# A change to a kernel

A Trainium2 kernel in raw Bass. Each change is traced through the code before it is run; then its result is given, and at the end why.

## The inputs

From the reference program:

~~~python
D_MODEL = 1024
BATCH = 1
SEQ = 512
DEPTH = 2
GRID_W = 64
CTX_LEN = 256
HEAD_DIM = 64
ROPE_BASE = 10000.0
EPS = 1e-6
NEG_INF = -1e30
ATTN_SCALE = HEAD_DIM ** -0.5
Q_BLOCK = 128
CHUNK = 128
A_GROUPS = 4
A_GROUP_DIM = 128
A_WIDTH = A_GROUPS * A_GROUP_DIM
B_HEADS = 4
B_QK_WIDTH = 2 * B_HEADS * HEAD_DIM
B_V_DIM = 2 * HEAD_DIM
B_V_WIDTH = B_HEADS * B_V_DIM
KV_START = 2 * A_WIDTH + B_QK_WIDTH
EVEN_IN = 2 * A_WIDTH + 2 * B_QK_WIDTH + B_V_WIDTH
EVEN_OUT = A_WIDTH + B_V_WIDTH
C_HEADS = 16
C_KV_HEADS = 4
C_GROUP = C_HEADS // C_KV_HEADS
WINDOW = 128
C_Q_WIDTH = C_HEADS * HEAD_DIM
C_KV_WIDTH = C_KV_HEADS * HEAD_DIM
C_IN = C_Q_WIDTH + 2 * C_KV_WIDTH
FFN_HIDDEN = ((8 * D_MODEL + 3 * 256 - 1) // (3 * 256)) * 256
N_EVEN = (DEPTH + 1) // 2
N_ODD = DEPTH // 2
N_MIXERS = 2
EXPAND = 2
D_INNER = EXPAND * D_MODEL
HG_HEAD_DIM = 128
HG_HEADS = D_INNER // HG_HEAD_DIM
HG_CHUNK = 32
N_HG_LAYERS = (DEPTH + 1) // 2
MLA_NOPE_DIM = 128
MLA_ROPE_DIM = 64
def setup_inputs(seed=0):
    out = dict(first_inputs(seed))
    for name, value in second_inputs(seed + 1).items():
        if name != "x":
            out[name + "_2"] = value
    return out
def setup_inputs(seed=0):
    import zlib
    import numpy as np
    out = dict(_drawn_inputs(seed))
    spreads = {}
    factors = {'norm1_g': 8.0,
     'norm2_g': 6.494,
     'sgu_b': 3.498,
     'diff_lq1': 200.0,
     'diff_lk1': 4.092,
     'diff_lq2': 4.177,
     'diff_subln_g': 8.0,
     'odd_sink': 8.0,
     'final_g': 2.7,
     'mla_qa_norm_2': 3.384,
     'ada_b_2': 3.043}
    for name, (base, spread) in spreads.items():
        noise = np.random.default_rng([zlib.crc32(name.encode()), seed]).standard_normal(out[name].shape)
        drawn = base * np.exp(spread * noise) if base else spread * noise
        out[name] = __import__('jax').numpy.asarray(drawn.astype(out[name].dtype))
    for name, factor in factors.items():
        out[name] = (out[name] * factor).astype(out[name].dtype)
    return out
~~~

## The kernel

This version passes the check below. Parts that the changes do not touch are left out, as marked.

~~~python
from contextlib import ExitStack
import math
import concourse.bass as bass
from concourse import mybir
F32 = mybir.dt.float32
F32R = mybir.dt.float32r
U8 = mybir.dt.uint8
BF16 = mybir.dt.bfloat16
ALU = mybir.AluOpType
ACT = mybir.ActivationFunctionType
AX_X = mybir.AxisListType.X
P = 128
D = 1024
DC = D // P
LAT, CTX = 512, 256
T = LAT + CTX
NT = T // P
QT = LAT // P
HID = 2816
HC = HID // P
EPS = 1e-6
HEAD = 64
SCALE = HEAD ** -0.5
LAM_INIT = 0.8 - 0.6 * math.exp(0.0)
HEADS = 16
MLA_SCALE = (128 + 64) ** -0.5
# ... lines 27 to 45 left out
PLAN_A = [("even_out", 2, 4), ("ffn_in0", 11, 4), ("ffn_out0", 2, 12),
          ("odd", 1, 12), ("odd_out", 2, 4), ("ffn_in1", 11, 4), ("ffn_out1", 2, 12),
          ("hg_out", 2, 8), ("mla_low", 1, 4), ("mla", 8, 4), ("mla_out", 2, 8)]
PLAN_B = [("even", 4, 5), ("hg", 16, 5)]
# ... lines 50 to 56 left out
    at, out = 0, {}
# ... lines 58 to 64 left out
COUNT = {name: (iters, per) for name, iters, per in PLAN_A + PLAN_B}
MOD = {}
for _l in range(2):
    for _i, _name in enumerate(("sh1", "sc1", "g1", "sh2", "sc2", "g2")):
        MOD[_name, _l] = 48 * _l + 8 * _i
    for _i, _name in enumerate(("sh", "sc", "gt")):
        MOD[_name, _l] = 96 + 24 * _l + 8 * _i
def build(nc, streamA, streamB, streamC, x_in, ctx2_in, smalls_in, consts_in, lvl_in, sgu_in, out):
    with ExitStack() as ctx:
# ... lines 74 to 76 left out
        def sem(name):
            if name not in sems:
                sems[name] = ctx.enter_context(nc.semaphore(name))
            return sems[name]
# ... lines 81 to 90 left out
        sq = sb("sq", [P, 2, T])
        rstd = sb("rstd", [P, T])
        consts = sb("consts", [P, N_CONST])
        smalls = sb("smalls", [P, N_SMALL])
        mod = sb("mod", [P, 144, 2])
        coef = sb("coef", [P, DC, 2])
# ... lines 97 to 102 left out
        gsq = sb("gsq", [P, DC, 2])
        FREE = 24832
        arena, arena_r = both("arena", [P, FREE])
        ps = ctx.enter_context(nc.psum_tensor("ps", [P, 8, 512], F32))
# ... lines 107 to 109 left out
        def SM(name):
            return smalls[:, SMALL[name][0]:SMALL[name][1]]
        ident, ones = C("ident"), C("ones")
# ... lines 113 to 163 left out
        E = dict(cat=tk(DC, T), u=tk(T), q=tk(T), k=tk(T), vT=tk(T), vvT=tk(T), vtok=tk(NT, P), vvtok=tk(NT, P),
# ... lines 165 to 186 left out
        H = dict(og=tk(HEADS // 2, T), S=tk(2, T), ql=tk(2, T), kl=tk(4, T))
        og_low_at = 16 * T
        H.update(vT=tk(T), A=rstd[:].rearrange("p (n c) -> p n c", c=P))
        HP = [dict(q=tk(T), z=tk(T), P=tk(2, T), k=tk(2, T), v=tk(NT, P)) for _ in range(2)]
# ... lines 191 to 217 left out
        SPLIT = [0, 1, 2, 3, 4, 5, 7]
# ... lines 219 to 226 left out
        FREE_AT, STATS_AT = {}, {}
# ... lines 228 to 237 left out
        def root_done(n):
            return n + 2 if n > 5 else n + 1
# ... lines 240 to 260 left out
        inv = st[:, 32:32 + NT]
        both_inv = st[:, 40:40 + 2 * QT]
        final_sq = sg[:, 0, 0:LAT]
# ... lines 264 to 266 left out
        def rstd_ps(t):
            return psf[:, 6 * 512 + t.start:6 * 512 + t.stop]
# ... lines 269 to 374 left out
        def _(pool):
# ... lines 376 to 415 left out
            pool.wait_ge(sem("hg_o"), HEADS)
# ... lines 417 to 419 left out
            pool.wait_ge(sem("ml_pl"), 8 * HEADS)
            split_A("mla_out")
        @block.tensor
        def _(pe):
# ... lines 424 to 449 left out
            def norm_stats(n):
                width = NORMS[n][4]
                cols = stat_cols(n)
                if n in SUMMED:
                    pe.wait_ge(sem("sq_added"), ADDED[n] + DC - 2)
# ... lines 455 to 463 left out
                    mm.then_inc(sem("stat_done"), 1)
                else:
                    for c in range(DC):
                        pe.wait_ge(sem("sq_ready"), SQ_AT[n] + c + 1)
                        for t in range(width // P):
                            mm = nc.tensor.matmul(cols[:, t:t + 1], sq[:, c % 2, t * P:(t + 1) * P], ones[:, 0:1],
                                                  start=c == 0 and t == 0, stop=c == DC - 1, skip_group_check=True)
                        mm.then_inc(sem("stat_done"), 1)
                pe.wait_ge(sem("rstd_ready"), root_done(n))
                for t in range(width // P):
                    mm = nc.tensor.transpose(rstd_ps(slice(t * P, (t + 1) * P)), inv[:, t:t + 1].broadcast_to([P, P]), ident)
                mm.then_inc(sem("rstd_spread"), 1)
            def context_stats():
# ... lines 477 to 490 stand in the diff
                for i, total in enumerate((final_sq, rstd)):
                    for t in range(QT):
                        nc.tensor.matmul(ps[:, 5, 2 * t + i:2 * t + i + 1], total[:, t * P:(t + 1) * P], ones[:, 0:1],
                                         start=i == 0 and t == 0, stop=False, skip_group_check=True)
            def both_squares(c):
                pe.wait_ge(sem("sq_ready"), SQ_AT[5] + c + 1)
                for t in range(QT):
                    mm = nc.tensor.matmul(ps[:, 5, 2 * t:2 * t + 2], sq[:, c % 2, t * P:(t + 1) * P], gsq[:, c, :], start=False,
                                          stop=c == DC - 1, skip_group_check=True)
                if c == DC - 1:
                    mm.then_inc(sem("stat_done"), 1)
            def both_spread():
                pe.wait_ge(sem("rstd_ready"), root_done(5))
                for t in range(QT):
                    mm = nc.tensor.transpose(rstd_ps(slice(t * P, (t + 1) * P)), both_inv[:, t:t + 1].broadcast_to([P, P]), ident)
                mm.then_inc(sem("rstd_spread"), 1)
            def final_spread():
# ... lines 508 to 510 left out
                mm.then_inc(sem("rstd_spread"), 1)
# ... lines 512 to 527 left out
            def ada_fold(group, bank, col, buf=0):
# ... lines 529 to 532 left out
                mm.then_inc(sem("ada_sum"), 1)
            def out_product(name, width):
                nk, last_slot = OUT[name], COUNT[name][1] - 1
                for g in range(2):
# ... lines 537 to 562 left out
                                block(k, n)
                    for k in range(head, nk - tail):
# ... lines 565 to 574 stand in the diff
                                pe.wait_ge(sem("product_free"), product_free(name, 4 * g + n, 0))
                            block(k, n)
                    for n in range(4 if tail else 0):
                        for k in range(nk - tail, nk):
                            if n == 0:
                                ready(k)
                            if name == "ffn_out1" and n == 3 and k == nk - 1:
                                both_sums()
# ... lines 583 to 589 stand in the diff
                            continue
                        if s == 1:
# ... lines 592 to 599 left out
                        if s == 2 and width == T:
                            pe.wait_ge(sem("ada_copied"), g + 12 * (l + 1) + 1)
# ... lines 602 to 607 stand in the diff
                rows = [slice(half * HEAD, (half + 1) * HEAD) for half in range(2)]
                def group(g):
# ... lines 610 to 612 left out
                    def ahead(s, t0, tn, ks):
                        if t0 == 0 and ks[0] == 0:
                            pe.wait_ge(sem("splitB"), splitB_after(name, g + 1, s))
                        t = slice(t0, t0 + tn)
# ... lines 617 to 638 left out
                    def turn(u):
                        pe.wait_ge(sem("ev_p"), g * 6 + u + 1)
                        if u > 0:
                            pe.wait_ge(sem("ev_pt"), g * 6 + u)
                        for n in range(0 if u < QT else QT, NT):
                            mm = nc.tensor.transpose(psf[:, 4 * 512 + n * P:4 * 512 + (n + 1) * P],
                                                     E["p"][:, 2 * (u % 2), n * P:(n + 1) * P], ident)
                        mm.then_inc(sem("ev_tr2"), 1)
# ... lines 647 to 736 left out
            def odd():
# ... lines 738 to 741 left out
                def values_to_tokens(chunks, at):
                    for i, n in enumerate(chunks):
                        mm = nc.tensor.transpose(psf[:, at + i * P:at + (i + 1) * P], vT[:, n * P:(n + 1) * P], ident)
                    mm.then_inc(sem("od_vtr"), 1)
# ... lines 746 to 839 left out
                def turn(U, h):
                    w = window(U)[4]
                    pe.wait_ge(sem("od_p"), 2 * U + h + 1)
                    if U == 0 and h == 0:
                        pe.wait_ge(sem("od_cp"), od_copied("t0"))
                    else:
                        pe.wait_ge(sem("od_pt"), 2 * U + h)
                    if h == 0 and U:
                        pe.wait_ge(sem("od_out"), U)
                    for n in range((w + CTX) // P):
                        mm = nc.tensor.transpose(psf[:, 4 * 512 + n * P:4 * 512 + (n + 1) * P], O["p"][:, h, n * P:(n + 1) * P], ident)
                    mm.then_inc(sem("od_tr"), 1)
                def values(U):
                    hp, qt, lo, hi, w = window(U)
                    tokens = list(range(lo, hi)) + [QT, QT + 1]
                    pe.wait_ge(sem("od_pt"), 2 * U + 2)
                    if U == 16:
                        pe.wait_ge(sem("od_cp"), od_copied("t1"))
                    for n, c in enumerate(tokens):
                        for h in range(2):
                            mm = nc.tensor.matmul(ps[h * HEAD:(h + 1) * HEAD, 5, P:2 * P],
                                                  vtok[hp // QT][:, c, h * HEAD:(h + 1) * HEAD],
                                                  O["pT"][:, h, n * P:(n + 1) * P], start=n == 0, stop=n == len(tokens) - 1,
                                                  skip_group_check=True)
                    mm.then_inc(sem("od_pv"), 1)
# ... lines 865 to 874 left out
            def hgrn():
                def tile(h, s, bank, ks=range(DC)):
                    split_product_B("hg", h, s, bank, 5, ks)
                def values_to_tokens(h):
                    pe.wait_ge(sem("hg_vT"), h + 1)
                    for n in range(NT):
                        mm = nc.tensor.transpose(psf[:, 1024 + n * P:1024 + (n + 1) * P], H["vT"][:, n * P:(n + 1) * P], ident)
                    mm.then_inc(sem("hg_vtr"), 1)
# ... lines 883 to 893 left out
                def step(h, e, follow, ahead):
                    nxt = h + 1
# ... lines 896 to 904 left out
                    if follow:
                        tile(nxt, 1, 2, second)
# ... lines 907 to 909 left out
                    if follow:
                        pe.wait_ge(sem("hg_q"), nxt + 1)
# ... lines 912 to 919 stand in the diff
                        tile(nxt, 3, 2, first)
                    pairs(h, 4)
                    if follow:
                        tile(nxt, 3, 2, second)
                    pairs(h, 5)
                    if follow:
                        pe.wait_ge(sem("hg_gate"), nxt * 2 + 1)
                        tile(nxt, 4, 0, first)
# ... lines 928 to 942 left out
                    for d in range(2):
                        pe.wait_ge(sem("hg_kt"), h * 2 + d + 1)
                        if d == 0 and follow:
                            pe.wait_ge(sem("hg_gate"), nxt * 2 + 2)
# ... lines 947 to 959 left out
                    if follow:
                        pe.wait_ge(sem("hg_z"), nxt + 1)
# ... lines 962 to 976 left out
                context = slice(LAT, T)
# ... lines 978 to 987 left out
                for k in range(DC):
                    pe.wait_ge(sem("a_ready"), a_before(5) + k + 1)
                    for s in range(2):
                        mm = part(s, [k], 2 * s, slice(0, LAT))
# ... lines 992 to 995 left out
                pe.wait_ge(sem("rstd_ready"), KEPT)
                tile(0, 2, 4)
                values_to_tokens(0)
                tile(0, 3, 6)
                pe.wait_ge(sem("hg_q"), 1)
# ... lines 1001 to 1009 stand in the diff
            def mla():
# ... lines 1011 to 1014 left out
                for t in range(QT):
                    for k in range(2):
                        nc.tensor.matmul(ps[:, 0, t:t + 1], M["qsq"][:, k, t * P:(t + 1) * P], ones[:, 0:1], start=k == 0,
# ... lines 1018 to 1067 left out
                def scores(h, e, at):
                    B = MP[e]
# ... lines 1070 to 1090 left out
                def step(h, e, follow):
                    n = h + 1
                    def turn(u):
                        pe.wait_ge(sem("ml_p"), h * 4 + u + 1)
                        for half in range(2):
                            if u > 0:
                                pe.wait_ge(sem("ml_pl"), (h * 4 + u) * 2 + half - 1)
                            for c in range(3):
                                at = (3 * half + c) * P
                                mm = nc.tensor.transpose(turned(half)[:, c, :], M["p"][:, u % 2, at:at + P], ident)
                            mm.then_inc(sem("ml_tr"), 1)
# ... lines 1102 to 1169 left out
            nc.tensor.matmul(ps[:, 3, 0:2], ones, E["lam"][:, 0:2], start=True, stop=True).then_inc(sem("lam_sum"), 1)
# ... lines 1171 to 1196 left out
        def _(act):
            def ada_copy(group, bank=None, buf=0, folded=None):
                act.wait_ge(sem("readC"), (group + 1) * RC)
                if folded is not None:
                    act.wait_ge(sem("ada_sum"), folded)
                src = ps[:, 5, 256:512] if bank is None else ps[:, bank, 0:256]
                nc.scalar.activation(rows[:, buf, 0:256], src, ACT.Copy).then_inc(sem("ada_copied"), 1)
            def root_table():
                nc.scalar.activation(st[:, 63:64], ones[:, 0:1], ACT.Sqrt)
            def square(n, c, src):
                width = NORMS[n][4]
                if n in SUMMED:
                    dst = rstd[:, 0:width] if c == 0 else sq[:, c % 2, 0:width]
                    if c >= 3:
                        act.wait_ge(sem("sq_added"), ADDED[n] + c - 2)
                else:
# ... lines 1213 to 1218 stand in the diff
                    act.dma_start(x_dram[:, c - 3:c + 1, 0:SPILL[n]], x[:, c - 3:c + 1, 0:SPILL[n]]).then_inc(x_out[c // 4], 16)
            def residual_square(n, c):
# ... lines 1221 to 1232 left out
                    square(n, c, x[:, c, 0:width])
                    spill(n, c)
# ... lines 1235 to 1241 stand in the diff
                norm_root(n)
                norm_bias(n)
            def shifted(n, c):
                m = MODULATED.index(n)
                shift = MOD[NORMS[n][3], NORMS[n][1]]
                if n in SPILL and c % 4 == 0:
                    act.wait_ge(x_out[c // 4], 16 * (SPILLS.index(n) + 1))
                act.wait_ge(sem("scaled"), DC * m + c + 1)
                for t0, tn, v in spans(n):
                    t = slice(t0, t0 + tn)
                    last = nc.scalar.activation((x_r if n in SPLIT else a)[:, c, t], a[:, c, t], ACT.Identity,
                                                bias=mod[:, shift + c, v:v + 1])
                last.then_inc(sem("a_high" if n in SPLIT else "a_ready"), 1)
            def norm_bias(n):
                if n in MODULATED:
                    for c in range(DC):
                        shifted(n, c)
                        if n == 5 and c == 3:
                            act.wait_ge(sem("rstd_spread"), KEPT)
                            nc.scalar.activation(kept, ps[:, 5, :], ACT.Copy).then_inc(sem("rstd_ready"), 1)
# ... lines 1262 to 1267 left out
            def x_back(n):
                w = SPILL[n]
# ... lines 1270 to 1282 stand in the diff
            def out_high(name, p, src):
                g, k = divmod(p, OUT[name])
# ... lines 1285 to 1288 left out
            def even():
                def group(g):
# ... lines 1291 to 1340 left out
                    nc.scalar.activation(E["lstd"], E["lstd"], ACT.Sqrt).then_inc(sem("ev_vstd"), 1)
# ... lines 1342 to 1366 left out
            def odd():
# ... lines 1368 to 1372 left out
                def exps(U):
# ... lines 1374 to 1376 left out
                    for h in range(2):
# ... lines 1378 to 1380 left out
                        nc.scalar.activation(O["p"][:, h, 0:w + CTX], psf[:, at:at + w + CTX], ACT.Exp, bias=st[:, 8 + h:9 + h],
                                             scale=SCALE, accum_out=st[:, 16 + h:17 + h]).then_inc(sem("od_exp"), 1)
# ... lines 1383 to 1388 left out
                def late(U):
                    hp, u = divmod(U, QT)
                    if u == 0 and hp == 2:
                        act.wait_ge(sem("od_vtr"), 2)
                        nc.scalar.activation(vtok[1][:, LAT:T], ps[:, 7, 0:CTX], ACT.Copy).then_inc(sem("od_cp"), 1)
# ... lines 1394 to 1401 left out
                    elif u == 2 and hp == 0:
                        act.wait_ge(sem("od_ctx"), 1)
                        nc.scalar.activation(k[1][:, LAT:T], ps[:, 7, 0:CTX], ACT.Copy).then_inc(sem("od_cp"), 1)
                    elif u == 2 and hp == 1:
                        act.wait_ge(sem("od_ctx"), 2)
                        nc.scalar.activation(vT[:, LAT:T], ps[:, 7, 0:CTX], ACT.Copy).then_inc(sem("od_cp"), 1)
# ... lines 1408 to 1432 left out
                act.dma_start(x[:, :, LAT:T], ctx2_in).then_inc(sem("ctx2_in"), 16)
            def out_finished(name, c):
                if c % 4 < 3:
                    act.wait_ge(sem("out_done"), out_done(name, c))
                else:
                    act.wait_ge(readA, readA_after(name, c // 4, COUNT[name][1] - 1))
            def out_squares(name, src, ready, n):
# ... lines 1440 to 1442 left out
                for p in range(4 if name == "even_out" else 0, 2 * nk):
                    if ready % 2 == 0 and p == nk - 2:
                        act.wait_ge(sem("source_ready"), ready)
# ... lines 1446 to 1455 stand in the diff
                    residual_square(n, c)
                    if n == 5 and c in (5, 6):
# ... lines 1458 to 1482 left out
            def hgrn():
# ... lines 1484 to 1487 left out
                def gate(h, e, d, bank):
# ... lines 1489 to 1491 left out
                    nc.scalar.activation(HP[e]["k"][:, 1 - d, :], src, ACT.Sigmoid, scale=-1.0).then_inc(sem("hg_gate"), 1)
                def bounded(g, e, d):
# ... lines 1494 to 1496 left out
                    nc.scalar.activation(k_, k_, ACT.Copy, scale=oml[:, d, bass.ds(g, 1), e]).then_inc(sem("hg_k"), 1)
                def values(h, e):
                    act.wait_ge(sem("hg_vtr"), h + 1)
                    nc.scalar.activation(HP[e]["v"].rearrange("p a b -> p (a b)"), psf[:, 1024:1024 + T], ACT.Copy) \
                        .then_inc(sem("hg_v"), 1)
# ... lines 1502 to 1505 left out
                def step(g, e, follow, ahead):
                    h, G = g * 2 + e, g + e
                    nxt, B = h + 1, HP[1 - e]
                    if follow:
                        evacuate(nxt, 0, 0, B["q"], ACT.Silu, "hg_q")
# ... lines 1511 to 1518 stand in the diff
                            high(nxt + 1, 0)
                        bounded(G, 1 - e, 1)
                    for d in range(2):
                        act.wait_ge(sem("hg_ktr"), h * 2 + d + 1)
                        nc.scalar.activation(flat(ktok(d))[:, d * P:], psf[:, 3072 - 1024 * d + d * P:3072 - 1024 * d + T], ACT.Copy) \
                            .then_inc(sem("hg_kt"), 1)
                    if follow:
                        evacuate(nxt, 4, 0, B["z"], ACT.Silu, "hg_z")
                        if ahead:
                            high(nxt + 1, 1)
                            high(nxt + 1, 2)
                    act.wait_ge(sem("hg_o"), h + 1)
                    nc.scalar.activation(H["kl"][:, 0, :], psf[:, 3072:3072 + T], ACT.Square).then_inc(sem("hg_osq"), 1)
                    act.wait_ge(sem("hg_inv"), h + 1)
                    nc.scalar.activation(inv[:, 0:NT], inv[:, 0:NT], ACT.Sqrt)
                    act.drain()
                    for n in range(NT):
                        last = nc.scalar.activation(H["kl"][:, 1, n * P:(n + 1) * P], psf[:, 3072 + n * P:3072 + (n + 1) * P],
                                                    ACT.Copy, scale=inv[:, n:n + 1])
                    last.then_inc(sem("hg_on"), 1)
# ... lines 1539 to 1556 left out
            def mla():
# ... lines 1558 to 1564 left out
                nc.scalar.activation(M["root"], M["root"], ACT.Sqrt).then_inc(sem("ml_set_act"), 1)
# ... lines 1566 to 1589 left out
                def exps(h, u):
# ... lines 1591 to 1594 left out
                    nc.scalar.activation(M["p"][:, c, :], psf[:, 1024 * c:1024 * c + T], ACT.Exp, bias=st[:, 8 + c:9 + c],
                                         scale=MLA_SCALE, accum_out=st[:, 16 + c:17 + c]).then_inc(sem("ml_exp"), 1)
                def step(h, e, follow):
                    n = h + 1
                    def copy_p(u):
                        for half in range(2):
                            act.wait_ge(sem("ml_tr"), (h * 4 + u) * 2 + half + 1)
                            nc.scalar.activation(rounded(M["pT"][:, 3 * half:3 * half + 3, u * P:(u + 1) * P]), turned(half), ACT.Copy) \
                                .then_inc(sem("ml_pt"), 1)
                    if follow:
                        weights(n, 1 - e)
                        positional(n, 1 - e)
                    copy_p(0)
                    exps(h, 2)
                    if follow:
                        latent_queries(n, 1 - e)
                    exps(h, 3)
                    copy_p(1)
                    copy_p(2)
                    if follow:
                        rotated(n, 1 - e)
                    copy_p(3)
                    if follow:
                        gate(n, 1 - e)
                    act.wait_ge(sem("ml_oc_done"), h + 1)
                    nc.scalar.activation(M["oc"], ps[:, 6, :], ACT.Copy).then_inc(sem("ml_oc"), 1)
                    if follow:
                        exps(n, 0)
                        exps(n, 1)
# ... lines 1624 to 1674 left out
        def _(dve):
            TT, TS, STT = nc.vector.tensor_tensor, nc.vector.tensor_scalar, nc.vector.scalar_tensor_tensor
            def norm_low(n, c):
                shift = MOD[NORMS[n][3], NORMS[n][1]]
                dve.wait_ge(sem("a_high"), DC * SPLIT.index(n) + c + 1)
                for t0, tn, v in spans(n):
                    t = slice(t0, t0 + tn)
# ... lines 1682 to 1727 stand in the diff
                dve.wait_ge(sem("stat_done"), STATS_AT[n])
# ... lines 1729 to 1735 stand in the diff
                    nc.vector.reciprocal(both_inv, both_inv).then_inc(sem("inv_ready"), 1)
                else:
                    TS(inv[:, 0:nt], stat_cols(n), 1.0 / D, EPS, ALU.mult, ALU.add)
                    dve.drain()
                    nc.vector.reciprocal(inv[:, 0:nt], inv[:, 0:nt]).then_inc(sem("inv_ready"), 1)
                if n == 0:
                    dve.wait_ge(sem("ada_sum"), 4)
                    m, b = ada_places(0, 4, 4)
                    ada_mod(flat(m), flat(b), 2, 0)
# ... lines 1745 to 1751 left out
                dve.wait_ge(sem("rstd_spread"), root_done(n))
                dve.drain()
                def add_back(c):
                    dve.drain()
                    TT(x[:, c, 0:width], x[:, c, 0:width], a[:, c, 0:width], ALU.add).then_inc(sem("x_ready"), 1)
                for c in range(DC):
                    for t0, tn, v in pieces(width):
                        t = slice(t0, t0 + tn)
                        if scale:
                            last = STT(a[:, c, t], x[:, c, t], coef[:, c, v:v + 1], rstd_ps(t), ALU.mult, ALU.mult)
                        else:
                            STT(a[:, c, t], a[:, c, t], coef[:, c, v:v + 1], rstd_ps(t), ALU.mult, ALU.mult)
                    if scale:
                        last.then_inc(sem("scaled"), 1)
                    if n in SPLIT and c >= 1:
                        norm_low(n, c - 1)
                    if n in (6, 8) and c == 0:
                        dve.wait_ge(sem("x_back"), 16 * (6 if n == 6 else 7))
                    if not scale:
                        add_back(c)
                if n in SPLIT:
                    norm_low(n, DC - 1)
            def ada_mod(dst, bias, bank, col):
                TT(dst, ps[:, bank, col:col + dst.shape[1]], bias, ALU.add)
# ... lines 1776 to 1782 stand in the diff
                return m, b
            def out_low(name, p, src):
# ... lines 1785 to 1788 left out
            def residual(name, gate, width, back, n, src):
# ... lines 1790 to 1792 left out
                def add_to_x(c):
# ... lines 1794 to 1797 left out
                    else:
                        dve.wait_ge(readA, readA_after(name, c // 4, COUNT[name][1] - 1))
                    for t0, tn, v in pieces(width):
                        xs, at = x[:, c, t0:t0 + tn], 1024 * (c % 4) + t0
                        last = STT(xs, psf[:, at:at + tn], mod[:, gate + c, v:v + 1], xs, ALU.mult, ALU.add)
# ... lines 1803 to 1810 stand in the diff
                    if 5 <= p - nk < 8:
                        add_square(n, p - nk - 4)
# ... lines 1813 to 1821 left out
            def final_scale(c):
                if c == 0:
                    dve.wait_ge(sem("rstd_ready"), KEPT)
# ... lines 1825 to 1836 left out
            def add_square(n, c):
                width = NORMS[n][4]
# ... lines 1839 to 1853 stand in the diff
                        TT(one(hidden_g[:, :, :, 0:width], g, j), sg[:, j, 0:width],
                           psf[:, (4 * j + 2) * 512:(4 * j + 2) * 512 + width], ALU.mult)
                        if j == 1:
                            dve.wait_ge(sem("ada_sum"), g + 12 * (l + 1) + 1)
# ... lines 1858 to 1863 stand in the diff
                TT(dst, dst, cos, ALU.mult)
            def even():
# ... lines 1866 to 1868 left out
                mod_p, bias_p = ada_places(2, 4)
                def group(g):
                    follow = g < 3
                    vps = psf[:, 3072:3072 + T].rearrange("p (n c) -> p n c", c=P)
                    def maxima(u):
# ... lines 1874 to 1879 left out
                        TS(st[:, 8 + c:10 + c], st[:, c:c + 2], -SCALE, None, ALU.mult).then_inc(sem("ev_mx"), 1)
                    def difference(u):
# ... lines 1882 to 1891 left out
                        STT(p0[:, LAT:T], p1[:, 0:CTX], st[:, 25 + c:26 + c], p0[:, LAT:T], ALU.mult, ALU.add).then_inc(sem("ev_p"), 1)
                    def rope_in(i, dst, bank):
# ... lines 1894 to 1897 left out
                        TT(dst[:, 0:LAT], dst[:, 0:LAT], E["tmp"][:, i, :], ALU.add).then_inc(sem("ev_rope"), 1)
# ... lines 1899 to 1918 left out
                    nc.vector.reciprocal(E["lstd"], E["lstd"]).then_inc(sem("ev_vinv"), 1)
# ... lines 1920 to 1922 left out
                    for n in range(NT):
                        last = TS(E["vtok"][:, n, :], vps[:, n, :], E["mv"][:, n, 0:1], E["lstd"][:, n:n + 1],
                                  ALU.subtract, ALU.mult)
                    last.then_inc(sem("ev_vn"), 1)
# ... lines 1927 to 1939 left out
                    dve.wait_ge(sem("ada_sum"), g * 2 + 6)
# ... lines 1941 to 1960 left out
            def odd():
                for i, name in enumerate(("ident", "maskl", "maskr")):
                    last = nc.vector.tensor_copy(band[:, i, :], C(name))
# ... lines 1964 to 2006 left out
            def hgrn():
# ... lines 2008 to 2049 left out
                def step(g, e, store, follow, ahead=True):
                    hd, B = g * 2 + e, HP[e]
                    nxt = hd + 1
# ... lines 2053 to 2073 left out
                    for i in range(5):
                        for d in range(2):
# ... lines 2076 to 2078 left out
                            add = added(d, n)
# ... lines 2080 to 2122 left out
            def mla():
# ... lines 2124 to 2170 left out
                def step(g, e, follow):
                    h = g * 2 + e
                    n = h + 1
                    def normalise(u):
                        c = u % 2
                        dve.wait_ge(sem("ml_exp"), h * 4 + u + 1)
                        nc.vector.reciprocal(st[:, 24 + c:25 + c], st[:, 16 + c:17 + c])
                        dve.drain()
                        TS(M["p"][:, c, :], M["p"][:, c, :], st[:, 24 + c:25 + c], None, ALU.mult).then_inc(sem("ml_p"), 1)
                    def low(u):
                        at = slice(u * P, (u + 1) * P)
                        for half in range(2):
                            n = slice(3 * half, 3 * half + 3)
                            dve.wait_ge(sem("ml_pt"), (h * 4 + u) * 2 + half + 1)
                            TT(ML["pT"][:, n, at], turned(half), plain(rounded(M["pT"][:, n, at])), ALU.subtract) \
                                .then_inc(sem("ml_pl"), 1)
                    normalise(0)
                    if follow:
                        weights_low(n, 1 - e)
                    normalise(1)
                    maxima(h, 2)
                    maxima(h, 3)
                    low(0)
                    normalise(2)
                    if follow:
                        queries_low(n, 1 - e)
                    normalise(3)
                    low(1)
                    if follow:
                        rope_q(n, 1 - e)
                    low(2)
                    if follow:
                        positional_low(n, 1 - e)
                    low(3)
                    if follow:
                        maxima(n, 0)
                        maxima(n, 1)
                    dve.wait_ge(sem("ml_o"), h + 1)
                    TT(one(og_g, g, e), ps[:, 6, :], MP[e]["z"], ALU.mult).then_inc(sem("ml_free"), 1)
# ... lines 2210 to 2271 left out
def make_consts(np):
# ... lines 2273 to 2291 left out
    inv = np.float32(10000.0) ** (-np.arange(16, dtype=np.float32) / np.float32(16))
# ... lines 2293 to 2372 left out
        for at in (0, HEAD):
# ... lines 2374 to 2394 left out
    for name, src in (("norm1_g", "norm1_g"), ("norm2_g", "norm2_g"), ("norm_pre", "norm_pre_2"), ("norm_post", "norm_post_2")):
# ... lines 2396 to 2420 left out
~~~

## The check

Each version is built for the chip and then run in the instruction-level simulator with its race detector on. The run must end, and the outputs must be finite and agree with the reference within bounds. A version can fail by a data race, a semaphore race, a deadlock, NaN or inf, wrong values, a read of memory that it has not written, or a refusal by the build. The simulator fills memory that was never written with NaN and refuses most reads of bytes that still belong to an earlier tile.

## Change 1, to the kernel above

~~~diff
--- before.py
+++ after.py
@@ -477,14 +477,13 @@
                 pe.wait_ge(sem("sq_added"), ADDED[4] + 1)
                 for t in range(CTX // P):
                     at = LAT + t * P
-                    mm = nc.tensor.matmul(ps[:, 5, 2 * QT + t:2 * QT + t + 1], rstd[:, at:at + P], ones[:, 0:1], start=t == 0,
+                    mm = nc.tensor.matmul(ps[:, 3, t:t + 1], rstd[:, at:at + P], ones[:, 0:1], start=t == 0,
                                           stop=True, skip_group_check=True)
                 mm.then_inc(sem("stat_done"), 1)
             def context_spread():
                 pe.wait_ge(sem("rstd_ready"), root_done(4))
                 for t in range(CTX // P):
-                    at = LAT + t * P
-                    mm = nc.tensor.transpose(rstd_ps(slice(at, at + P)), inv[:, QT + t:QT + t + 1].broadcast_to([P, P]), ident)
+                    mm = nc.tensor.transpose(ps[:, 1, t * P:(t + 1) * P], inv[:, QT + t:QT + t + 1].broadcast_to([P, P]), ident)
                 mm.then_inc(sem("rstd_spread"), 1)
             def both_sums():
                 pe.wait_ge(sem("sq_added"), ADDED[5] + DC - 3)
@@ -565,10 +564,6 @@
                         if name == "ffn_out1" and g == 0:
                             if k == 2:
                                 ada_fold(35, 7, 256)
-                            if k == 14:
-                                context_stats()
-                            if k == 18:
-                                context_spread()
                         ready(k)
                         for n in range(4):
                             if k == 0:
@@ -583,7 +578,7 @@
                             block(k, n)
             def ffn_in(l, width):
                 name = f"ffn_in{l}"
-                with pe.Fori(0, COUNT[name][0]) as g:
+                def turn(g):
                     for s in range(RA):
                         pe.wait_ge(sem("ffn_up_free" if s % 2 else "ffn_gate_free"), g * 2 + (24 * l + s // 2 + 1))
                         if s == 0:
@@ -602,6 +597,16 @@
                         if s == RA - 1:
                             ada_fold(g + 12 * (l + 1), 7, 256)
                         split_product_A(name, g, s, 2 * s, width, 1 + 2 * l)
+                if l == 0:
+                    with pe.Fori(0, COUNT[name][0]) as g:
+                        turn(g)
+                else:
+                    for g in range(COUNT[name][0]):
+                        turn(g)
+                        if g == 2:
+                            context_stats()
+                        if g == 5:
+                            context_spread()
             def even():
                 name = "even"
                 first, second, whole = range(DC // 2), range(DC // 2, DC), range(DC)
@@ -912,8 +917,8 @@
                         tile(nxt, 2, 0, first)
                     pairs(h, 2)
                     if follow:
+                        values_to_tokens(nxt)
                         tile(nxt, 2, 0, second)
-                        values_to_tokens(nxt)
                     pairs(h, 3)
                     if follow:
                         pe.wait_ge(sem("hg_v"), nxt + 1)
@@ -1001,9 +1006,8 @@
                 tile(0, 4, 0)
                 pe.wait_ge(sem("hg_z"), 1)
                 tile(1, 0, 0)
-                with pe.Fori(0, HEADS // 2 - 1) as g:
-                    for e in range(2):
-                        step(g * 2 + e, e, True, True)
+                for h in range(HEADS - 2):
+                    step(h, h % 2, True, True)
                 step(HEADS - 2, 0, True, False)
                 step(HEADS - 1, 1, False, False)
                 pe.wait_ge(sem("source_ready"), 5)
@@ -1213,6 +1217,8 @@
                     dst = sq[:, c % 2, 0:width]
                     if c >= 2:
                         act.wait_ge(sem("stat_done"), STATS_AT[n] - DC + c - 1)
+                if n == 5 and c == 0:
+                    nc.scalar.activation(final_sq, src, ACT.Square, scale=SM("final_g")[:, 0:1])
                 nc.scalar.activation(dst, src, ACT.Square).then_inc(sem("sq_ready"), 1)
             def spill(n, c):
                 if n in SPILL and c % 4 == 3:
@@ -1235,7 +1241,7 @@
             def norm_root(n):
                 act.wait_ge(sem("inv_ready"), n + 1)
                 r = inv[:, QT:NT] if n == 4 else both_inv if n == 5 else inv[:, 0:NORMS[n][4] // P]
-                nc.scalar.activation(r, r, ACT.Sqrt).then_inc(sem("rstd_ready"), 1)
+                nc.scalar.activation(r, r, ACT.Sqrt, scale=float(D) if n == 5 else 1.0).then_inc(sem("rstd_ready"), 1)
             def norm(n):
                 if n not in FROM_PRODUCT:
                     norm_squares(n)
@@ -1270,13 +1276,24 @@
                 act.dma_start(x[:, :, 0:w], x_dram[:, :, 0:w]).then_inc(sem("x_back"), 16)
             def ffn_in(l, width):
                 name = f"ffn_in{l}"
-                with act.Fori(0, COUNT[name][0]) as g:
+                def turn(g):
                     ada_copy(g + 12 * (l + 1), folded=g + 12 * (l + 1))
                     for j in range(2):
                         act.wait_ge(readA, readA_after(name, g, 2 * j))
                         act.wait_ge(sem("ffn_up_free"), g * 2 + (24 * l + j + 1))
                         nc.scalar.activation(sg[:, j, 0:width], psf[:, 4 * j * 512:4 * j * 512 + width], ACT.Silu) \
                             .then_inc(sem("ffn_gate_free"), 1)
+                if l == 0:
+                    with act.Fori(0, COUNT[name][0]) as g:
+                        turn(g)
+                else:
+                    for g in range(COUNT[name][0]):
+                        turn(g)
+                        if g == 3:
+                            norm_root(4)
+                        if g == 6:
+                            for c in range(DC):
+                                shifted(4, c)
                 act.wait_ge(readA, readA_after(name, COUNT[name][0] - 1, RA - 1))
                 x_back(1 + 2 * l)
                 ada_copy(12 * (l + 1) + COUNT[name][0], folded=12 * (l + 1) + COUNT[name][0])
@@ -1446,10 +1463,6 @@
                     out_high(name, p, src)
                     if p == 4:
                         root_table()
-                    if n == 5 and p == 16:
-                        norm_root(4)
-                    if n == 5 and 21 <= p < 21 + 2 * DC and p % 2:
-                        shifted(4, (p - 21) // 2)
                     if 3 <= p - nk < 7:
                         residual_square(n, p - nk - 3)
                 for c in range(4, DC):
@@ -1511,8 +1524,8 @@
                         high(nxt, 3)
                         evacuate(nxt, 1, 2, H["vT"], ACT.Copy, "hg_vT")
                         high(nxt, 4)
+                        values(nxt, 1 - e)
                         gate(nxt, 1 - e, 0, 0)
-                        values(nxt, 1 - e)
                         bounded(G, 1 - e, 0)
                         gate(nxt, 1 - e, 1, 2)
                         if ahead:
@@ -1682,46 +1695,35 @@
                     last = STT(a_r[:, c, t], a[:, c, t], mod[:, shift + c, v:v + 1], x_r[:, c, t].bitcast(F32),
                                ALU.add, ALU.subtract)
                 last.then_inc(sem("a_ready"), 1)
-            def context(p):
+            def context_squares():
                 t = slice(LAT, T)
-                if p == 0:
-                    nc.vector.memset(gsq[:], 1.0)
+                nc.vector.memset(gsq[:], 1.0)
+                dve.drain()
+                TT(gsq[:, :, 0], SM("final_g"), SM("final_g"), ALU.mult)
+                dve.wait_ge(sem("ctx2_in"), 16)
+                TT(rstd[:, t], x[:, 0, t], x[:, 0, t], ALU.mult)
+                for c in range(1, DC):
+                    TT(sq[:, 0, t], x[:, c, t], x[:, c, t], ALU.mult)
                     dve.drain()
-                    STT(gsq[:, :, 0], SM("final_g"), 1.0 / D, SM("final_g"), ALU.mult, ALU.mult)
-                    dve.wait_ge(sem("ctx2_in"), 16)
-                if 2 <= p < 2 + DC:
-                    c = p - 2
+                    last = TT(rstd[:, t], rstd[:, t], sq[:, 0, t], ALU.add)
                     dve.drain()
-                    if c == 0:
-                        TT(rstd[:, t], x[:, c, t], x[:, c, t], ALU.mult)
-                    else:
-                        TT(sq[:, 0, t], x[:, c, t], x[:, c, t], ALU.mult)
-                        dve.drain()
-                        last = TT(rstd[:, t], rstd[:, t], sq[:, 0, t], ALU.add)
-                        if c == DC - 1:
-                            last.then_inc(sem("sq_added"), 1)
-                if p == 11:
-                    dve.wait_ge(sem("ada_sum"), 36)
-                    m, b = ada_places(35, 1, 4)
-                    ada_mod(m[:, 0, :], b[:, 0, :], 7, 256)
-                if p == 15:
-                    dve.wait_ge(sem("stat_done"), STATS_AT[4])
-                    TS(inv[:, QT:NT], ps[:, 5, 2 * QT:2 * QT + CTX // P], 1.0 / D, EPS, ALU.mult, ALU.add)
-                    dve.drain()
-                    nc.vector.reciprocal(inv[:, QT:NT], inv[:, QT:NT]).then_inc(sem("inv_ready"), 1)
-                    gain = SM("norm_pre")[:, 0:16].rearrange("p (c v) -> p c v", v=2)
-                    m = MOD["sc", 0]
-                    STT(coef[:], mod[:, m:m + DC, :], 1.0, gain, ALU.add, ALU.mult)
-                    dve.drain()
-                    TT(coef[:, :, 0], coef[:, :, 0], SM("final_g"), ALU.mult)
-                if p == 19:
-                    dve.wait_ge(sem("rstd_spread"), root_done(4))
-                if 20 <= p <= 20 + 2 * DC and p % 2 == 0:
-                    c = (p - 20) // 2
-                    if c < DC:
-                        STT(a[:, c, t], x[:, c, t], coef[:, c, 1:2], rstd_ps(t), ALU.mult, ALU.mult).then_inc(sem("scaled"), 1)
-                    if c > 0:
-                        norm_low(4, c - 1)
+                last.then_inc(sem("sq_added"), 1)
+            def context_inverse():
+                dve.wait_ge(sem("stat_done"), STATS_AT[4])
+                TS(inv[:, QT:NT], ps[:, 3, 0:CTX // P], 1.0 / D, EPS, ALU.mult, ALU.add)
+                dve.drain()
+                nc.vector.reciprocal(inv[:, QT:NT], inv[:, QT:NT]).then_inc(sem("inv_ready"), 1)
+                gain = SM("norm_pre")[:, 0:16].rearrange("p (c v) -> p c v", v=2)
+                m = MOD["sc", 0]
+                STT(coef[:], mod[:, m:m + DC, :], 1.0, gain, ALU.add, ALU.mult)
+                dve.drain()
+                TT(coef[:, :, 0], coef[:, :, 0], SM("final_g"), ALU.mult)
+            def context_scaled():
+                t = slice(LAT, T)
+                dve.wait_ge(sem("rstd_spread"), root_done(4))
+                dve.drain()
+                for c in range(DC):
+                    STT(a[:, c, t], x[:, c, t], coef[:, c, 1:2], ps[:, 1, 0:CTX], ALU.mult, ALU.mult).then_inc(sem("scaled"), 1)
             def norm(n):
                 gains, l, scale, shift, width = NORMS[n]
                 gain = SM(gains)[:, 16 * l:16 * l + 16].rearrange("p (c v) -> p c v", v=2) if scale or shift else None
@@ -1729,7 +1731,7 @@
                 nt = width // P
                 if n == 5:
                     stats = ps[:, 5, 0:2 * QT].rearrange("p (t i) -> p t i", i=2)
-                    TS(both_inv[:, QT:2 * QT], stats[:, :, 1], 1.0 / D, EPS, ALU.mult, ALU.add)
+                    TS(both_inv[:, QT:2 * QT], stats[:, :, 1], EPS * D, None, ALU.add)
                     dve.drain()
                     STT(both_inv[:, 0:QT], both_inv[:, QT:2 * QT], EPS, stats[:, :, 0], ALU.mult, ALU.add)
                     dve.drain()
@@ -1776,7 +1778,7 @@
             def ada_last(l):
                 dve.wait_ge(sem("ada_sum"), 12 * (l + 2))
                 m, b = ada_places(12 * (l + 1) + 11, 1, 4)
-                ada_mod(m[:, 0, :], b[:, 0, :], 4, 0)
+                ada_mod(m[:, 0, :], b[:, 0, :], 7 if l else 4, 256 if l else 0)
             def ada_places(first, n, c=8):
                 m = mod[:, c * first:c * (first + n), :].rearrange("p (g c) v -> p g (c v)", c=c)
                 b = SM("ada_b")[:, 2 * c * first:2 * c * (first + n)].rearrange("p (g c) -> p g c", c=2 * c)
@@ -1803,8 +1805,8 @@
                     last.then_inc(sem("product_free"), 1)
                 for p in range(4 if name == "even_out" else 0, 2 * nk):
                     out_low(name, p, src)
-                    if n == 5:
-                        context(p)
+                    if n == 5 and p == 11:
+                        ada_last(1)
                     if p == nk + 1:
                         for c in range(4):
                             add_to_x(c)
@@ -1839,15 +1841,12 @@
                 dve.wait_ge(sem("sq_ready"), SQ_AT[n] + c + 1)
                 dve.drain()
                 if n == 5:
-                    if c == 1:
-                        TS(final_sq, rstd[:, 0:LAT], gsq[:, 0, 0:1], None, ALU.mult)
-                        dve.drain()
                     STT(final_sq, sq[:, c % 2, 0:LAT], gsq[:, c, 0:1], final_sq, ALU.mult, ALU.add)
                 TT(rstd[:, 0:width], rstd[:, 0:width], sq[:, c % 2, 0:width], ALU.add).then_inc(sem("sq_added"), 1)
             def ffn_in(l, width):
                 name = f"ffn_in{l}"
                 m, b = ada_places(12 * (l + 1), 11, 4)
-                with dve.Fori(0, COUNT[name][0]) as g:
+                def turn(g):
                     for j in range(2):
                         dve.wait_ge(readA, readA_after(name, g, 2 * j + 1))
                         dve.wait_ge(sem("ffn_gate_free"), g * 2 + (24 * l + j + 3))
@@ -1858,6 +1857,20 @@
                             ada_mod(flat(m[:, bass.ds(g, 1), :]), flat(b[:, bass.ds(g, 1), :]), 7, 256)
                         dve.drain()
                         dve.sem_inc(sem("ffn_up_free"), 1)
+                if l == 0:
+                    with dve.Fori(0, COUNT[name][0]) as g:
+                        turn(g)
+                else:
+                    context_squares()
+                    for g in range(COUNT[name][0]):
+                        turn(g)
+                        if g == 3:
+                            context_inverse()
+                        if g == 6:
+                            context_scaled()
+                        if g == 7:
+                            for c in range(DC):
+                                norm_low(4, c)
                 dve.sem_inc(sem("source_ready"), 1)
             def rope(dst, rotated, tmp, cos, sin):
                 TT(tmp, rotated, sin, ALU.mult)
~~~

### Trace

1. Hunks in order.
   - PE `context_stats` moves from bank 5 columns 8.. to `ps[:, 3, t:t + 1]`; `context_spread` moves from `rstd_ps` (bank 7) to `ps[:, 1, ...]`. Both calls leave `ffn_out1`.
   - PE `ffn_in` is unrolled for l = 1, with stats after turn 2 and spread after turn 5.
   - PE hgrn puts `values_to_tokens(nxt)` before the second half of tile 2, and its loop becomes Python.
   - ACT squares chunk 0 into `final_sq` with a scale. `norm_root` gets scale D for n = 5. `ffn_in` l = 1 is unrolled, with `norm_root(4)` after turn 3 and `shifted(4, c)` after turn 6. The same calls leave `out_squares`. hgrn `values` goes before `gate`.
   - DVE `context(p)` becomes three functions plus `norm_low(4, c)`, placed before turn 0 and after turns 3, 6 and 7. `gsq`, the norm 5 constants, `ada_last` and `add_square` change.

2. Could unrolling starve a wait? Follow the chain. DVE runs `context_squares` first and waits `ctx2_in` 16; that DMA stands in ACT's `odd()`, which comes before `ffn_in1`. It increments `sq_added`. PE finishes turns 0..2, waits `ADDED[4] + 1`, and increments `stat_done`. DVE finishes turn 3 and waits `STATS_AT[4]`, which PE met after its turn 2. `inv_ready` reaches 5. ACT finishes turn 3, and `norm_root(4)` waits `n + 1` = 5 and raises `rstd_ready` to 5. PE finishes turn 5 and waits `root_done(4)` = 5. DVE finishes turn 6 and waits `rstd_spread` 5. ACT after turn 6 waits `scaled`; DVE issues those without ACT. DVE turn 7 needs ACT's turn 7, which follows ACT's shifts; `norm_low` then waits `a_high`, already issued. Every link points backward, so there is no cycle.

3. Do the counters keep their order? `sq_added`, `stat_done`, `inv_ready`, `rstd_ready`, `rstd_spread`, `scaled` and `a_high` each got norm 4's share between norms 3 and 5 before, and still do, on the same engine. `a_ready` for norm 4 comes from DVE after all of norm 3's. No wait can be met by a different increment.

4. Are banks 1 and 3 free? `split_product_A(name, g, s, 2 * s, width, ...)` with width 512 fills banks 0, 2, 4, 6, one bank each. The ACT source is `4 * j * 512` (banks 0, 4) and the DVE source `(4 * j + 2) * 512` (2, 6). `ada_fold` uses bank 7, and the unbanked `ada_copy` bank 5. Nothing printed in turn touches 1 or 3 at that width. In `ffn_out1`, `1024 * (c % 4)` with 512 columns again means even banks, so a late DVE read of bank 1 meets no PE write. In bank 3, `start=t == 0` clears the bits as the Trainium skill's PSUM page describes; column 1 then finds a clear bit and overwrites. Each `STT` and `TS` takes one PSUM tensor. Legal and ordered by `stat_done` and `rstd_spread`.

5. Are the SBUF columns free? `context_squares` writes `rstd[:, 512:768]` and `sq[:, 0, 512:768]`; norm 3 works on 0:512. `x[:, :, 512:768]` holds the second context; `x_back(3)` would have destroyed it in the earlier order had its width covered it, so those columns are spared. PE in `ffn_in1` reads `x_r` and `a_r` over 0:512. Could out staging in `ffn_out1` overwrite `a[:, c, 512:768]`, now written earlier? The bodies of `out_high` and `out_low` are left out; previously those columns were filled from p = 20 while staging ran to p = 43, and nothing printed writes them.

6. Is the modulation ready when `context_inverse` reads it? `MOD["sc", 0]` is 96 + 8 = 104, so chunks 104..111. Groups carry 4 chunks: 26 and 27. Turn g adds group 24 + g, so turns 2 and 3 supply them, and the call sits after turn 3, whose `ada_mod` is followed by `dve.drain()`. The shift, chunks 96..103, is groups 24 and 25, earlier still. `coef` is rewritten after norm 3 has finished with it on the same engine, and `context_scaled` drains before reading it. This is exactly tight and correct.

7. Group 35: PE still runs `ada_fold(35, 7, 256)` at k = 2. `ada_last(1)` waits 12 * 3 = 36, takes place 24 + 11 = 35 and reads bank 7 column 256, the same as the removed lines. For l = 0 it still reads bank 4 column 0.

8. Norm 5 arithmetic. Formerly S0 = Σx²g²/D, v1 = Σx²/D + EPS, v0 = EPS·v1 + S0. Now `gsq[:, :, 0]` is g², v1' = Σx² + EPS·D = D·v1, and v0' = EPS·v1' + Σx²g² = D·v0. Reciprocal, then Sqrt with scale 1024, gives sqrt(D/(D·v)), the old value, for both halves of `both_inv`. `final_sq` starts as (g₀x)² from ACT, and `add_square` adds gsq·sq for c = 1 onward; the removed `TS` supplied the same start from `rstd`. The new `TS` with one add and `None` is the form used elsewhere. The column `SM("final_g")[:, 0:1]` is chunk 0.

9. Is ACT's write of `final_sq` ordered? It overwrites `sg[:, 0]`, last read by DVE in `ffn_in1` turn 10. DVE drains after that, and ACT reaches `square` behind `residual_square`'s wait on DVE's x; that line is left out, but x itself needs the same wait. In the other direction, DVE's c = 1 waits `SQ_AT[5] + 2`, and ACT's own increments follow the new write; ACT is strict FIFO, and the kernel covers earlier ACT writes this way in `shifted`. PE reads it only after `ADDED[5] + DC - 3`.

10. hgrn. PE's `values_to_tokens(nxt)` waits `hg_vT` from ACT's evacuation of tile 1, finished by PE before. It writes banks 2 and 3; tile 2 is half accumulated in banks 0 and 1, so its bits survive. ACT then runs `values` (needs `hg_vtr`, already ahead of tile 2's second half) and then `gate` (needs tile 2 complete). PE's next needs are `hg_v` before tile 3 reuses bank 2, and `hg_gate` before tile 4 reuses bank 0; ACT issues them in that order. Swapping both sides alike removes a dependency and closes no cycle. Had only ACT moved, `values` would simply have waited longer.

11. Loop counts: `range(HEADS - 2)` is 14 heads, as 7 × 2 was, with e = h % 2. Plain integers for g already reach `readA_after` and `ada_copy`; `bass.ds(g, 1)` with an integer is an ordinary slice. The helper `one` is left out.

12. Weighing: no certain fault was met. The riskiest new access is the read of `mod` for `coef` in the middle of `ffn_in1`, closed by `if g == 3: context_inverse()` after the turn that writes group 27. What remains is possible aliasing in unseen staging lines. The forecast is that it passes.

Verdict before the run: it passes the check (chance of passing: 85 in 100).

### Result

The version passed the check. It also gave the right result on a Trainium2 chip.

## Why change 1 passed

A near version failed with a data race:

~~~text
PsumBankConflict: PSUM bank conflict (core 0): PE WRITE(ps) and the earlier DVE READ(ps) both use PSUM bank 5, partitions 0-31, and nothing orders them: the earlier instruction is DVE instruction #1037 and engine PE is only synchronized with DVE instructions through #1036.
Prior Instruction I-22030 : DVE TensorScalarPtr wait:S[stat_done]>=5 out=[dt.float32@st_set+36:[[64, 128], [1, 2]]] in=[dt.float32@ps_set+2568:[[4096, 128], [1, 2]], 0.0009765625, 0.000001] op0=AluOpType.mult reverse0=False op1=AluOpType.add reverse1=False apply_transpose=False is_tensor_scalar_addr=False is_scalar_tensor_tensor=False is_tensor_tensor_scan=False negate_second_output=False 
[cut]
~~~

From that version to this one:

~~~diff
--- before.py
+++ after.py
@@ -478,5 +478,5 @@
                 for t in range(CTX // P):
                     at = LAT + t * P
-                    mm = nc.tensor.matmul(ps[:, 5, 2 * QT + t:2 * QT + t + 1], rstd[:, at:at + P], ones[:, 0:1], start=t == 0,
+                    mm = nc.tensor.matmul(ps[:, 3, t:t + 1], rstd[:, at:at + P], ones[:, 0:1], start=t == 0,
                                           stop=True, skip_group_check=True)
                 mm.then_inc(sem("stat_done"), 1)
@@ -484,6 +484,5 @@
                 pe.wait_ge(sem("rstd_ready"), root_done(4))
                 for t in range(CTX // P):
-                    at = LAT + t * P
-                    mm = nc.tensor.transpose(rstd_ps(slice(at, at + P)), inv[:, QT + t:QT + t + 1].broadcast_to([P, P]), ident)
+                    mm = nc.tensor.transpose(ps[:, 1, t * P:(t + 1) * P], inv[:, QT + t:QT + t + 1].broadcast_to([P, P]), ident)
                 mm.then_inc(sem("rstd_spread"), 1)
             def both_sums():
@@ -1712,5 +1711,5 @@
             def context_inverse():
                 dve.wait_ge(sem("stat_done"), STATS_AT[4])
-                TS(inv[:, QT:NT], ps[:, 5, 2 * QT:2 * QT + CTX // P], 1.0 / D, EPS, ALU.mult, ALU.add)
+                TS(inv[:, QT:NT], ps[:, 3, 0:CTX // P], 1.0 / D, EPS, ALU.mult, ALU.add)
                 dve.drain()
                 nc.vector.reciprocal(inv[:, QT:NT], inv[:, QT:NT]).then_inc(sem("inv_ready"), 1)
@@ -1725,5 +1724,5 @@
                 dve.drain()
                 for c in range(DC):
-                    STT(a[:, c, t], x[:, c, t], coef[:, c, 1:2], rstd_ps(t), ALU.mult, ALU.mult).then_inc(sem("scaled"), 1)
+                    STT(a[:, c, t], x[:, c, t], coef[:, c, 1:2], ps[:, 1, 0:CTX], ALU.mult, ALU.mult).then_inc(sem("scaled"), 1)
             def norm(n):
                 gains, l, scale, shift, width = NORMS[n]
~~~

`ffn_in1` still carries modulation work. ACT's unbanked `ada_copy` reads `ps[:, 5, 256:512]` each turn, and PE's `ada_fold(g + 12 * (l + 1), 7, 256)` writes bank 7. The context statistics moved into this loop, so bank 5 stopped being a quiet place.

The near version read `ps[:, 5, 2 * QT:2 * QT + CTX // P]`. The message prints that as offset 2568 = 5·512 + 8. DVE's `TS` in `context_inverse` was still unordered against a PE write of bank 5, with PE synchronized only through #1036. The writer's line is cut from the message. It is likely the modulation product that `ada_copy` evacuates.

Different columns do not help: the PSUM page makes bank × quadrant the unit of collision. The rule comes from the message and that page.

Here the sums go to `ps[:, 3, t:t + 1]` and the spread to `ps[:, 1, ...]`. At width 512 the products take banks 0, 2, 4, 6, so 1 and 3 have no other printed user in this loop, and `stat_done` and `rstd_spread` order the reads. The old `rstd_ps` place was 6·512 + 512, bank 7, shared with the fold; no run shown reports a conflict there.

Before the change the work stood in `ffn_out1`, after this loop's modulation copies.

The trace in hindsight. The forecast was right. Step 4 decided it: it gave the products the even banks, `ada_fold` bank 7 and `ada_copy` bank 5, which leaves 1 and 3 free. Recounted: groups 26 and 27 cover chunks 104..111, turn 3 adds group 27, 14 heads are 7 × 2, and norm 5's factor D cancels.

Step 12 ranked the `mod` read as riskiest; the near version's run shows that the bank choice was the narrower point. Steps 4, 5, 9 and 11 rested partly on left-out lines: other users of banks 1 and 3, the staging in `out_high` and `out_low`, the wait before `square`, and `one`. For the checked run the pass settles these; the chip result was right as well.

To carry over. When a PSUM reduction is moved into another loop, list every user of its bank in that loop, modulation folds and copies at other columns included, because a collision goes by bank and quadrant and not by column.
